# A change to a kernel

A Trainium2 kernel in raw Bass. Each change is traced through the code before it is run; then its result is given, and at the end why.

## The inputs

From the reference program:

~~~python
D_MODEL = 1024
BATCH = 1
SEQ = 1024
DEPTH = 1
CHUNK = 64
N_META = 16
D_CONV = D_MODEL
CONV_W = 3
N_FOX_HEADS = 16
FOX_HEAD_DIM = 64
D_ATT = N_FOX_HEADS * FOX_HEAD_DIM
N_GROUPS = 4
EXPERTS_PER_GROUP = 8
N_EXPERTS = N_GROUPS * EXPERTS_PER_GROUP
TOP_K_IN_GROUP = 2
D_EXPERT = 512
Q_BLOCK = 128
MOE_BLOCK = 128
EPS = 1e-6
SPLIT_SIZES = (D_CONV, D_CONV, D_CONV, D_ATT, D_ATT, D_ATT, N_FOX_HEADS, D_MODEL, D_MODEL)
IN_COLS = sum(SPLIT_SIZES)
kernel_name = "hybrid_conv_fox_hiermoe_block"
_drawn_inputs = setup_inputs
def setup_inputs(seed: int = 0) -> dict:
    key = jax.random.key(seed)
    ks = jax.random.split(key, 24)
    nrm = lambda k, shape, s: jax.random.normal(k, shape, jnp.float32) * s
    Dm = D_MODEL
    return {
        "x": nrm(ks[0], (BATCH, SEQ, Dm), 1.0),
        "meta_tokens": nrm(ks[1], (N_META, Dm), 1.0),
        "norm1_g": 1.0 + nrm(ks[2], (DEPTH, Dm), 0.02),
        "w_in": nrm(ks[3], (DEPTH, Dm, IN_COLS), Dm ** -0.5),
        "b_forget": jax.random.uniform(ks[4], (DEPTH, N_FOX_HEADS), jnp.float32, 1.0, 4.0),
        "conv_w": nrm(ks[5], (DEPTH, CONV_W, D_CONV), CONV_W ** -0.5),
        "w_conv_out": nrm(ks[6], (DEPTH, D_CONV, Dm), D_CONV ** -0.5),
        "q_norm_g": 1.0 + nrm(ks[7], (DEPTH, FOX_HEAD_DIM), 0.02),
        "k_norm_g": 1.0 + nrm(ks[8], (DEPTH, FOX_HEAD_DIM), 0.02),
        "w_att_out": nrm(ks[9], (DEPTH, D_ATT, Dm), D_ATT ** -0.5),
        "w_merge_out": nrm(ks[10], (DEPTH, Dm, Dm), Dm ** -0.5),
        "norm2_g": 1.0 + nrm(ks[11], (DEPTH, Dm), 0.02),
        "w_router_group": nrm(ks[12], (DEPTH, Dm, N_GROUPS), Dm ** -0.5),
        "b_router_group": nrm(ks[13], (DEPTH, N_GROUPS), 0.01),
        "w_router_expert": nrm(ks[14], (DEPTH, Dm, N_EXPERTS), Dm ** -0.5),
        "b_router_expert": nrm(ks[15], (DEPTH, N_EXPERTS), 0.01),
        "w_exp_gate": nrm(ks[16], (DEPTH, N_EXPERTS, Dm, D_EXPERT), Dm ** -0.5),
        "w_exp_up": nrm(ks[17], (DEPTH, N_EXPERTS, Dm, D_EXPERT), Dm ** -0.5),
        "w_exp_down": nrm(ks[18], (DEPTH, N_EXPERTS, D_EXPERT, Dm), D_EXPERT ** -0.5),
    }
def setup_inputs(seed=0):
    import zlib
    import numpy as np
    out = dict(_drawn_inputs(seed))
    spreads = {}
    factors = {'q_norm_g': 5.332, 'k_norm_g': 6.167, 'b_router_group': 5.889, 'b_router_expert': 4.175}
    for name, (base, spread) in spreads.items():
        noise = np.random.default_rng([zlib.crc32(name.encode()), seed]).standard_normal(out[name].shape)
        drawn = base * np.exp(spread * noise) if base else spread * noise
        out[name] = __import__('jax').numpy.asarray(drawn.astype(out[name].dtype))
    for name, factor in factors.items():
        out[name] = (out[name] * factor).astype(out[name].dtype)
    return out
~~~

## The kernel

This version passes the check below. Parts that the changes do not touch are left out, as marked.

~~~python
from contextlib import ExitStack
import concourse.bass as bass
from concourse import mybir
F32 = mybir.dt.float32
F32R = mybir.dt.float32r
BF16 = mybir.dt.bfloat16
I32 = mybir.dt.int32
ALU = mybir.AluOpType
ACT = mybir.ActivationFunctionType
AX = mybir.AxisListType
P = 128
BANK = 512
D = 1024
KT = D // P
SEQ = 1024
NB = SEQ // P
META = 16
L = SEQ + META
H, HD = 16, 64
NG, EPG = 4, 8
NE = NG * EPG
# ... lines 22 to 24 left out
SLOTS = 2 * SEQ
XROWS = SLOTS + P
MAXBLK = SLOTS // P + NE - 1
# ... lines 28 to 33 left out
        self.base = (nc.sbuf_base + 63) // 64 * 64
        self.size = nc.sbuf_top - self.base
    def at(self, name, offset, shape, dtype=F32):
        n = 4
        for s in shape[1:]:
            n *= s
        if dtype == BF16:
            n //= 2
        assert offset + n <= self.size, (name, offset + n, self.size)
        return self.nc.alloc_sbuf_tensor_at(name, shape, dtype, offset=self.base + offset)
def f32(ap):
    return ap.bitcast(F32)
def gate(eng, sem, value, passed):
    eng.wait_ge(sem, value)
    eng.sem_inc(passed, 1)
# ... lines 49 to 52 left out
def norm1(nc, mem, sem, ctx, io, hT):
    h_hi, h_lo = hT
    base = 66560
    x_sb = [mem.at(f"n1_x{i}", base + 4096 * i, [P, D]) for i in range(2)]
    xn = [mem.at(f"n1_xn{i}", base + 8192 + 4096 * i, [P, D]) for i in range(2)]
    g_b = mem.at("n1_g", base + 16384, [P, D])
    sq = mem.at("n1_sq", base + 20480, [P, D])
    stat = mem.at("n1_stat", base + 24576, [P, 8])
    epsc = io["eps"]
    ident = io["ident"]
    pT = [ctx.enter_context(nc.psum_tensor(f"n1_T{i}", [P, KT, P], F32)) for i in range(2)]
    x_in = [sem(f"n1_x_in{i}") for i in range(2)]
    g_in, consts = sem("n1_g_in"), sem("n1_consts")
    squared, rms, recip, xn_done, turned, hi_done, lo_done = (
        sem("n1_" + s) for s in ("squared", "rms", "recip", "xn_done", "turned", "hi", "lo"))
    x_blocks = io["x"].rearrange("b (t p) d -> (b t) p d", p=P)
# ... lines 69 to 72 left out
    with nc.Block() as block:
# ... lines 74 to 97 left out
        def _(act):
            def front(n, s):
                r = rows(n)
                act.wait_ge(x_in[s], 16 * ((n + 2 - s) // 2) if isinstance(n, int) else 8 * (n - s) + 16)
                act.activation(sq[0:r, :], x_sb[s][0:r, :], ACT.Square,
                               accum_out=stat[0:r, s:s + 1]).then_inc(squared, 1)
# ... lines 104 to 107 left out
            def back(n, s):
                r = rows(n)
                act.wait_ge(turned, n + 3)
                act.activation(h_hi[:, :, hcols(n, r)], pT[s][:, :, 0:r], ACT.Copy).then_inc(hi_done, 1)
# ... lines 112 to 124 left out
        def _(dve):
            dve.sem_inc(xn_done, 2)
            dve.sem_inc(recip, 2)
            dve.sem_inc(lo_done, 2)
            def front(n, s):
                r = rows(n)
                dve.wait_ge(rms, n + 1)
                dve.reciprocal(stat[0:r, 4 + s:5 + s], stat[0:r, 2 + s:3 + s]).then_inc(recip, 1)
                dve.wait_ge(recip, n + 3)
                dve.wait_ge(turned, n + 1)
                dve.scalar_tensor_tensor(out=xn[s][0:r, :], in0=x_sb[s][0:r, :],
                                         scalar=stat[0:r, 4 + s:5 + s], in1=g_b[0:r, :],
                                         op0=ALU.mult, op1=ALU.mult).then_inc(xn_done, 1)
# ... lines 138 to 155 left out
        def _(pe):
            pe.sem_inc(turned, 2)
            pe.wait_ge(consts, 3)
            def turn(n, s):
                r = rows(n)
                pe.wait_ge(xn_done, n + 3)
# ... lines 162 to 164 left out
                last.then_inc(turned, 1)
# ... lines 166 to 171 left out
class WeightUnits:
    def __init__(self, mem, sem, name, base, slots):
# ... lines 174 to 180 left out
        self.hi_done, self.lo_done, self.used, self.passed = (
            sem(f"{name}_{s}") for s in ("whi", "wlo", "wused", "passed"))
# ... lines 183 to 195 left out
        last = None
# ... lines 197 to 202 left out
def conv_merge(nc, mem, sem, ctx, io, hT, cT):
    h_hi, h_lo = hT
    conv_hi_sb, conv_lo_sb = cT
    base = 132096
# ... lines 207 to 228 left out
    y0_done, y1_done, conv_hi, conv_lo, fchain, f_out, stored = (
        sem("cm_" + s) for s in ("y0", "y1", "conv_hi", "conv_lo", "fchain", "f_out", "stored"))
    sgb_done, part_done, part_stored, sgb_stored, passed, part_free, sgb_free = (
        sem("cm_" + s) for s in ("sgb", "part", "part_stored", "sgb_stored", "pool_passed", "part_free", "sgb_free"))
    w_in, w_conv = io["w_in"][0], io["w_conv_out"][0]
    with nc.Block() as block:
# ... lines 235 to 249 left out
        def _(pool):
            pool.wait_ge(fchain, 10)
            one_rows = ones[0:H, :].bitcast(F32R)
            for r, c in enumerate((c_hi, c_lo)):
                pool.dma_start(io["qb"][:, HD + r, :], c[:, 0:SEQ]).then_inc(stored, 16)
                pool.dma_start(io["qb"][:, HD + 2 + r, :], one_rows[:, 0:SEQ]).then_inc(stored, 16)
                pool.dma_start(io["kb"][:, HD + r, :], one_rows).then_inc(stored, 16)
            for r, c in enumerate((fa, fx)):
                c = c[:].bitcast(F32R)
                pool.dma_start(io["kb"][:, HD + 2 + r, 0:META], c[:, SEQ:L]).then_inc(stored, 16)
                pool.dma_start(io["kb"][:, HD + 2 + r, META:L], c[:, 0:SEQ]).then_inc(stored, 16)
            with pool.Fori(0, KT) as m:
                gate(pool, part_done, m + 2, passed)
                pool.dma_start(io["part"][bass.ds(m, 1)].rearrange("a p t -> p (a t)"), part[:]).then_inc(part_stored, 16)
                gate(pool, sgb_done, m + 2, passed)
                pool.dma_start(io["sgb"][bass.ds(m, 1)].rearrange("a p t -> p (a t)"), sgb[:]).then_inc(sgb_stored, 16)
# ... lines 266 to 269 left out
            pool.wait_ge(stored, 160)
        @block.scalar
        def _(act):
# ... lines 273 to 283 left out
            with act.Fori(0, KT) as m:
# ... lines 285 to 291 left out
                act.activation(y0[:], z[:, 0:SEQ], ACT.Copy,
                               scale=cw[:, bass.ds(m, 1), 0]).then_inc(y0_done, 1)
                ring.split_hi(act, 3 * m + 4, 1, m + 1)
                act.wait_ge(evac[2], m + 2)
                act.activation(conv_hi_sb[:, bass.ds(m, 1), :], cv[:], ACT.Copy).then_inc(conv_hi, 1)
# ... lines 297 to 404 left out
def qkv(nc, mem, sem, ctx, io, hT):
    h_hi, h_lo = hT
    HPC = BANK // HD
    CT = BANK // P
    base = 66560
# ... lines 410 to 413 left out
    t_hi = mem.at("qk_thi", base, [P, 2, CT, L], F32R)
    t_lo = mem.at("qk_tlo", base + 33280, [P, 2, CT, L], F32R)
# ... lines 416 to 418 left out
    sq = mem.at("qk_sq", base + 12288, [P, BANK])
# ... lines 420 to 423 left out
    ident = io["ident"]
    mm = [ctx.enter_context(nc.psum_tensor(f"qk_mm{i}", [P, BANK], F32)) for i in range(3)]
    pT = [ctx.enter_context(nc.psum_tensor(f"qk_T{i}", [P, CT, P], F32)) for i in range(3)]
# ... lines 427 to 429 left out
    (whi, wlo, w_used, sp_passed, pool_passed, mm_done, sq_done, summed, rms_done,
     rstd_done, freed, turned, t_hi_done, evac, gains_in, gains, stored, v_done, pe_passed) = (sem("qk_" + n) for n in names)
# ... lines 432 to 434 left out
    PASSES = dict(q=(0, 0, NB), k=(2, 2 * NB, NB + 1), v=(4, 2 * NB + 2 * (NB + 1), NB + 1))
# ... lines 436 to 440 left out
        first = t * P if gcol == 2 else META + t * P if t < NB else 0
        return tile[:, bass.ds(c, 1), :, first:first + rows(t)].rearrange("p a ct t -> p (a ct) t")
    with nc.Block() as block:
# ... lines 444 to 458 left out
        def _(pool):
# ... lines 460 to 464 left out
            pool.affine_select(out=eye[:], in_=eye[:], compare_op=ALU.not_equal, fill=1.0, base=0,
                               pattern=[[-1, P]], channel_multiplier=1)
            pool.affine_select(out=mask[:], in_=mask[:], compare_op=ALU.is_ge, fill=NEG, base=0,
                               pattern=[[-1, P]], channel_multiplier=1)
            pool.affine_select(out=maskT[:], in_=maskT[:], compare_op=ALU.is_ge, fill=NEG, base=0,
                               pattern=[[1, P]], channel_multiplier=-1)
            pool.affine_select(out=sel[:], in_=sel[:], compare_op=ALU.is_ge, fill=0.0, base=-MROW,
                               pattern=[[-2, NB]], channel_multiplier=1).then_inc(masks, 1)
            pool.wait_ge(masks, 5)
            pool.affine_select(out=sel[:], in_=sel[:], compare_op=ALU.is_ge, fill=0.0, base=MROW + 1,
                               pattern=[[2, NB]], channel_multiplier=-1)
            for name in ("q", "k"):
                n0, g0, blocks = PASSES[name]
                width = SEQ if name == "q" else L
                with pool.Fori(0, 2) as c:
# ... lines 480 to 482 left out
                    for part, row, tile in places:
                        heads = io[part][:, row:row + HD, :].rearrange("(c ct h) d t -> h c d ct t", c=2, h=2)
                        for h in range(2):
                            pool.dma_start(heads[h, bass.ds(c, 1)].rearrange("a d ct t -> (a d) ct t"),
                                           tile[h * HD:(h + 1) * HD, bass.ds(c, 1), :, 0:width]
                                           .rearrange("p a ct t -> p (a ct) t")).then_inc(stored, 16)
                    if name == "q":
                        pool.wait_ge(stored, 96 * c + 96)
                        pool.sem_inc(t_free, 1)
            pool.wait_ge(stored, 320)
# ... lines 493 to 517 left out
        def _(act):
            def front(g, t):
# ... lines 520 to 522 left out
                act.activation(sq[0:r, :], mm[t % 3][0:r, :], ACT.Square).then_inc(sq_done, 1)
# ... lines 524 to 526 left out
            def back(g, t, c, gcol):
                act.wait_ge(turned, g + (t + 3))
# ... lines 529 to 532 left out
            for gcol, name in ((2, "q"), (1, "k")):
                n0, g0, blocks = PASSES[name]
# ... lines 535 to 546 left out
            n0, g0, blocks = PASSES["v"]
# ... lines 548 to 558 left out
        def _(dve):
# ... lines 560 to 565 left out
            def norm(g, t):
# ... lines 567 to 573 left out
                dve.wait_ge(turned, g + (t + 1))
# ... lines 575 to 585 left out
            for gcol, name in ((2, "q"), (1, "k")):
                n0, g0, blocks = PASSES[name]
# ... lines 588 to 599 left out
        def _(pe):
            pe.sem_inc(w_used, 7)
            pe.sem_inc(turned, 2)
# ... lines 603 to 620 left out
            def turn(g, t):
# ... lines 622 to 629 left out
                last.then_inc(turned, 1)
            for name in ("q", "k"):
                n0, g0, blocks = PASSES[name]
# ... lines 633 to 639 left out
            n0, g0, blocks = PASSES["v"]
# ... lines 641 to 643 left out
def attention(nc, mem, sem, ctx, io, aT):
# ... lines 645 to 648 left out
    base = 65536
    tiles = {}
    for name, rows, cols in (("qa", P, SEQ), ("qb", MROW + MR, SEQ), ("ka", P, L), ("kb", MROW + MR, L)):
# ... lines 652 to 667 left out
    zero = mem.at("at_zero", base + 1408, [P, L])
    ident = io["ident"]
# ... lines 670 to 677 left out
    (consts, rows_done, s_done, max_done, chain, nt_done, m_turned, m_done, st_done,
     exp_done, pv_done, o_done, inverted, divided, o_hi, o_lo, sp_passed, pool_passed, pe_passed) = (sem("at_" + n) for n in names)
# ... lines 680 to 696 left out
        first = max(0, kb - QB * c) if kb < NB else 0
        return slice(P * first, BANK), (META if kb == NB else P), (0 if kb == NB else META + P * kb)
    def at(hp, par, n=0):
        return 2 * NBL * hp + (NBL * par + n)
# ... lines 701 to 704 left out
        first = 2 * (n - FIRST_PIECES)
# ... lines 706 to 713 left out
        head(0, 0, first=True)
# ... lines 715 to 720 left out
    with nc.Block() as block:
        @block.sync
        def _(sp):
            with sp.Fori(0, H // 2) as hp:
                for par in range(2):
                    gate(sp, pv_done, at(hp, par - 1) + CREDIT, sp_passed)
                    v = io["v"][:, bass.ds(hp * P + par * HD, HD)]
                    cols = slice(par * HD, (par + 1) * HD)
                    sp.dma_start(v_sb[par][:, 0:NB, cols], v[0:SEQ].rearrange("(b p) d -> p b d", p=P))\
                      .then_inc(v_in[par], 16)
                    sp.dma_start(v_sb[par][0:META, NB, cols], v[SEQ:L]).then_inc(v_in[par], 16)
# ... lines 732 to 748 left out
        def _(act):
# ... lines 750 to 755 left out
            def exp(hp, par, n):
                c, kb = BLOCKS[n]
                cols, r, _ = geometry(c, kb)
# ... lines 759 to 787 left out
        def _(dve):
            dve.sem_inc(o_lo, 2)
            dve.memset(zero[:], 0.0).then_inc(consts, 1)
# ... lines 791 to 819 left out
            def invert(hp, c, quarter):
                if quarter == 0:
                    dve.wait_ge(o_done, 8 * hp + (2 * c + 6))
                cols = slice(quarter * P, (quarter + 1) * P)
                dve.reciprocal(sums[c][:, cols], sums[c][:, cols]).then_inc(inverted, 1)
# ... lines 825 to 859 left out
        def _(pe):
# ... lines 861 to 877 left out
            def scores(hp, par, n):
                c, kb = BLOCKS[n]
                cols, r, a = geometry(c, kb)
# ... lines 881 to 894 left out
            def values(hp, par, n):
                c, kb = BLOCKS[n]
                cols, r, _ = geometry(c, kb)
# ... lines 898 to 907 left out
            def turn(hp, par):
                pe.wait_ge(nt_done, 2 * hp + (par + 1))
                pe.sem_inc(pe_passed, 1)
                pe.transpose(pm[0:MROW + MR, 0:P], nt[:], ident[:]).then_inc(m_turned, 1)
# ... lines 912 to 929 left out
def merge(nc, mem, sem, ctx, io, aT, mT):
    m_hi, m_lo = mT
    base = 65536
# ... lines 933 to 940 left out
    read, merged_done, hi_done, lo_done = (sem("mg_" + s) for s in ("read", "merged_done", "hi", "lo"))
    halves = [slice(0, BANK), slice(BANK, SEQ)]
    with nc.Block() as block:
        @block.sync
        def _(sp):
            with sp.Fori(0, KT // 2) as i:
                for u in range(2):
                    m = 2 * i + u
                    ring.load(sp, io["w_att_out"][0][:, bass.ds(m * P, P)], m, u)
                    gate(sp, merged_done, m + 1, ring.passed)
                    for dst, src in ((part[u], io["part"]), (sgb[u], io["sgb"])):
                        sp.dma_start(dst[:], src[bass.ds(m, 1)].rearrange("a p t -> p (a t)"))\
                          .then_inc(tiles_in[u], 16)
        @block.scalar
        def _(act):
            def merged_hi(m):
                act.wait_ge(merged_done, m + 3)
                act.activation(m_hi[:, bass.ds(m, 1), :], merged[:].unsqueeze(1), ACT.Copy).then_inc(hi_done, 1)
            ring.split_hi(act, 0, 0, 0)
            with act.Fori(0, KT // 2 - 1) as i:
# ... lines 961 to 967 left out
        def _(dve):
            dve.sem_inc(ring.lo_done, 2)
            dve.sem_inc(merged_done, 2)
            def merged_lo(m, u, use):
# ... lines 972 to 977 left out
                dve.tensor_tensor(m_lo[:, bass.ds(m, 1), :], merged[:].unsqueeze(1),
                                  f32(m_hi[:, bass.ds(m, 1), :]), ALU.subtract).then_inc(lo_done, 1)
            ring.split_lo(dve, 0, 0)
            with dve.Fori(0, KT // 2 - 1) as i:
# ... lines 982 to 988 left out
        def _(pe):
            pe.sem_inc(ring.used, 2)
            with pe.Fori(0, KT // 2) as i:
                for u in range(2):
# ... lines 993 to 1006 stand in the diff
    sq = mem.at("rs_sq", base + 20480, [P, D])
    base += 24576
    wr = mem.at("rs_wr", base, [P, KT, NR])
    wr_hi = mem.at("rs_wrhi", base + 1152, [P, KT, NR], F32R)
    wr_lo = mem.at("rs_wrlo", base + 2304, [P, KT, NR], F32R)
    br = mem.at("rs_br", base + 3456, [P, NR])
    stat = mem.at("rs_stat", base + 3648, [P, 8])
    ident = io["ident"]
    py = [ctx.enter_context(nc.psum_tensor(f"rs_y{i}", [P, D], F32)) for i in range(2)]
# ... lines 1016 to 1024 stand in the diff
    w_o = io["w_merge_out"][0].rearrange("(k p) c -> p k c", p=P)
    with nc.Block() as block:
        @block.sync
        def _(sp):
            for q in range(4):
# ... lines 1030 to 1032 left out
                if q == 0:
                    sp.dma_start(wr[:, :, 0:NG], io["w_router_group"][0].rearrange("(k p) c -> p k c", p=P)).then_inc(consts_in, 16)
                    sp.dma_start(wr[:, :, NG:NR], io["w_router_expert"][0].rearrange("(k p) c -> p k c", p=P)).then_inc(consts_in, 16)
                    sp.dma_start(br[:, 0:NG], io["b_router_group"].partition_broadcast(P)).then_inc(consts_in, 16)
                    sp.dma_start(br[:, NG:NR], io["b_router_expert"].partition_broadcast(P)).then_inc(consts_in, 16)
# ... lines 1038 to 1054 stand in the diff
                if k % 2 == 0:
                    act.wait_ge(raw_in, 8 * k + 16)
                act.activation(w_hi[:, k, :], raw[:, k % 2, :], ACT.Copy).then_inc(whi, 1)
            act.wait_ge(consts_in, 80)
# ... lines 1059 to 1065 stand in the diff
            def back(t):
                act.wait_ge(turned, t + 1)
                if t:
                    act.wait_ge(logits_mm, t)
                act.activation(t_hi[:], pT[:], ACT.Copy).then_inc(thi_done, 1)
# ... lines 1071 to 1076 left out
        def _(dve):
# ... lines 1078 to 1080 left out
            dve.wait_ge(wrhi_done, 1)
            dve.tensor_tensor(wr_lo[:], wr[:], f32(wr_hi[:]), ALU.subtract).then_inc(wrlo_done, 1)
            def front(t):
                dve.wait_ge(y_done, t + 1)
# ... lines 1085 to 1096 stand in the diff
                dve.tensor_tensor(t_lo[:], pT[:], f32(t_hi[:]), ALU.subtract).then_inc(tlo_done, 1)
                dve.wait_ge(logits_mm, t + 1)
                dve.tensor_tensor(logits[:, t, :], pl[:, 0:NR], br[:], ALU.add).then_inc(logits_done, 1)
            front(0)
# ... lines 1101 to 1105 left out
        def _(pe):
            def product(t):
                for k in range(KT):
                    if t == 0:
                        pe.wait_ge(wlo, k + 1)
                    elif k == 0 and t >= 2:
                        pe.wait_ge(x2_done, 2 * t - 2)
                    for c in range(2):
                        cols = slice(c * BANK, (c + 1) * BANK)
                        rows = slice(t * P, (t + 1) * P)
                        last = split3(pe, py[t % 2][:, cols], m_hi[:, k, rows], m_lo[:, k, rows],
                                      w_hi[:, k, cols], w_lo[:, k, cols], k == 0, k == KT - 1)
                last.then_inc(y_done, 1)
            def route(t):
                pe.wait_ge(xn_done, t + 1)
# ... lines 1121 to 1127 stand in the diff
                if t:
                    pe.wait_ge(logits_done, t)
                else:
                    pe.wait_ge(wrlo_done, 1)
                for k in range(KT):
                    last = split3(pe, pl[:, 0:NR], t_hi[:, k, :], t_lo[:, k, :], wr_hi[:, k, :], wr_lo[:, k, :],
                                  k == 0, k == KT - 1)
                last.then_inc(logits_mm, 1)
            product(0)
            for t in range(1, NB):
                product(t)
                if t >= 2:
                    score(t - 2)
                route(t - 1)
# ... lines 1142 to 1148 stand in the diff
        t = mem.at("rt_" + name, offset[0], [P, *shape], dtype)
        n = 4
        for d in shape:
            n *= d
        offset[0] += (n + 31) // 32 * 32
        return t
    jrev4, jrev32, j32 = tile("jrev4", NB, NG), tile("jrev32", NB, NE), tile("j32", NE)
    step128 = tile("step128", NB, NE)
    before, pidx, pidx128 = tile("before", P), tile("pidx", 1), tile("pidx128", 1)
    iot = tile("iot", NB, NE, dtype=I32)
    iot4, iotj, iot8, iotp = (tile("iot4", NB, NG, dtype=I32), tile("iotj", NE, dtype=I32),
                              tile("iot8", NB, NE, dtype=I32), tile("iotp", 1, dtype=I32))
    gmax, gsum, gsel = tile("gmax", NB), tile("gsum", NB), tile("gsel", NB)
    d4, e4, oh4, c4 = (tile(n, NB, NG) for n in ("d4", "e4", "oh4", "c4"))
    lem, lem2, d32, c32, oh1, oh2, both = (tile(n, NB, NE) for n in ("lem", "lem2", "d32", "c32", "oh1", "oh2", "both"))
    m1, m2, dm, em, sel, w1 = (tile(n, NB) for n in ("m1", "m2", "dm", "em", "sel", "w1"))
    tot, pos, hit = tile("tot", NB, NE), tile("pos", NB, NE), tile("hit", NB, NE)
# ... lines 1166 to 1172 stand in the diff
    names = ("chain", "consts", "iotas", "d4_done", "e4_done", "dm_done", "em_done", "both_done", "ranked", "tab_done",
             "tab_stored", "tab_in", "zeroed")
    (chain, consts, iotas, d4_done, e4_done, dm_done, em_done, both_done, ranked, tab_done,
     tab_stored, tab_in, zeroed) = (sem("rt_" + n) for n in names)
    lg, le = logits[:, :, 0:NG], logits[:, :, NG:NG + NE]
    def wide(ap, n):
        return ap.unsqueeze(2).to_broadcast([P, ap.shape[1], n])
    with nc.Block() as block:
# ... lines 1181 to 1187 stand in the diff
            sp.dma_start(table[:], io["tab"].rearrange("(o p) c -> o (p c)", o=1)).then_inc(tab_in, 16)
            sp.wait_ge(tab_in, 16)
            sp.wait_ge(zeroed, 16)
        @block.gpsimd
        def _(pool):
            pool.iota(iot[:], pattern=[[0, NB], [-1, NE]], base=NE, channel_multiplier=0).then_inc(iotas, 1)
            pool.iota(iot4[:], pattern=[[0, NB], [-1, NG]], base=NG, channel_multiplier=0).then_inc(iotas, 1)
# ... lines 1195 to 1201 stand in the diff
                               pattern=[[1, P]], channel_multiplier=-1).then_inc(iotas, 1)
        @block.scalar
        def _(act):
# ... lines 1205 to 1209 left out
        def _(dve):
# ... lines 1211 to 1215 left out
            dve.wait_ge(iotas, 7)
# ... lines 1217 to 1247 left out
            link(dve.reciprocal(weights[:, 0, :], w1[:]))
            link(dve.tensor_tensor(weights[:, 1, :], weights[:, 0, :], em[:], ALU.mult))
# ... lines 1250 to 1263 left out
            link(dve.tensor_copy(dest[:], destf[:]))
# ... lines 1265 to 1284 left out
        @block.tensor
        def _(pe):
            pe.wait_ge(both_done, 1)
# ... lines 1288 to 1299 stand in the diff
    x_sb = mem.at("ex_x", base, [P, D])
    y_sb = mem.at("ex_y", base + 4096, [P, D])
    h_hi = mem.at("ex_hhi", base + 8192, [P, KE, P], F32R)
# ... lines 1303 to 1305 left out
    ident = io["ident"]
    p_gate, p_up = (ctx.enter_context(nc.psum_tensor("ex_p" + n, [P, DE], F32)) for n in ("gate", "up"))
    p_y = ctx.enter_context(nc.psum_tensor("ex_py", [P, D], F32))
    p_xT = ctx.enter_context(nc.psum_tensor("ex_pxT", [P, KT, P], F32))
    p_hT = ctx.enter_context(nc.psum_tensor("ex_phT", [P, KE, P], F32))
# ... lines 1311 to 1320 stand in the diff
    def order(unit, b, last=False):
        if unit != DOWN and isinstance(b, int) and b == 0:
            return 2 * unit
        return 6 * b + (4 if last else (-2, 0, 8)[unit])
    def entry(eng, b, column, most):
        at = slice(4 * b + column, 4 * b + column + 1) if isinstance(b, int) else bass.ds(4 * b + column, 1)
        return eng.value_load(table[0:1, at], min_val=0, max_val=most)
    def move_rows(eng, b, dma):
        n = entry(eng, b, 3, P)
        with eng.If(n < 65):
            dma(64)
        with eng.Else():
            with eng.If(n < 81):
                dma(80)
            with eng.Else():
                with eng.If(n < 97):
                    dma(96)
                with eng.Else():
                    dma(P)
    def blocks(eng):
        return eng.value_load(table[0:1, 2:3], min_val=SLOTS // P - 2, max_val=MAXBLK - 2) + 2
# ... lines 1342 to 1352 stand in the diff
                        before = order(unit, 0) if isinstance(b, int) and b == 1 else order(unit, b - 1)
                        gate(sp, wlo, before + s + 1, passed)
                    w = io[("w_exp_gate", "w_exp_up", "w_exp_down")[unit]][0][bass.ds(e, 1)]
                    w = w.rearrange("o (s k p) c -> s p (o k) c", s=2, p=P)[s]
                    dst = raw[2 * unit + s][:].rearrange("p (k c) -> p k c", c=D if unit == DOWN else DE)
                    sp.dma_start(dst, w).then_inc(raw_in[2 * unit + s], 16)
            n = blocks(sp)
            e = entry(sp, 0, 0, NE - 1)
            load(GATE, 0, e)
            load(UP, 0, e)
            load(DOWN, 0, e)
# ... lines 1364 to 1399 stand in the diff
                done = products[unit][1]
                for s in range(2):
                    act.wait_ge(raw_in[2 * unit + s], 16 * b + 16)
# ... lines 1403 to 1406 left out
            def x_split(b):
                act.wait_ge(x_turned, b + 1)
                act.activation(x_hi[:], p_xT[:], ACT.Copy).then_inc(xhi_done, 1)
            def y_out(b):
                act.wait_ge(down_done, b + 1)
                act.wait_ge(y_free, b + 1)
                act.activation(y_sb[:, 0:BANK], p_y[:, 0:BANK], ACT.Copy).then_inc(y0_done, 1)
# ... lines 1414 to 1418 left out
            n = blocks(act)
# ... lines 1420 to 1424 left out
            def step(b, first=False):
                split(GATE, b)
                if not first:
                    y_out(b - 2)
                split(UP, b)
                act.wait_ge(h_turned, b)
                act.activation(h_hi[:], p_hT[:], ACT.Copy).then_inc(hhi_done, 1)
                silu(b)
                split(DOWN, b - 1, first)
                x_split(b + 1)
            step(1, first=True)
            with act.Fori(2, n) as b:
                step(b)
# ... lines 1438 to 1443 left out
        def _(dve):
            def split(unit, b, last=False):
                for s in range(2):
                    dve.wait_ge(whi, order(unit, b, last) + (s + 1))
                    cols = slice(s * HALF, (s + 1) * HALF)
# ... lines 1449 to 1462 left out
            def y_out(b):
                dve.wait_ge(down_done, b + 1)
                dve.wait_ge(y_free, b + 1)
                dve.tensor_copy(y_sb[:, BANK:D], p_y[:, BANK:D]).then_inc(y1_done, 1)
            n = blocks(dve)
            dve.memset(x_sb[:], 0.0).then_inc(x_clear, 1)
# ... lines 1469 to 1472 left out
            def step(b, first=False):
                hidden(b - 1, first)
                split(GATE, b)
                if not first:
                    y_out(b - 2)
                split(UP, b)
                h_split(b - 1)
                split(DOWN, b - 1)
                x_split(b + 1)
# ... lines 1482 to 1490 left out
        def _(pe):
            def product(unit, b, x, outs, final=False):
                kt = KE if unit == DOWN else KT
                for k in range(kt):
                    if k % (kt // 2) == 0:
                        pe.wait_ge(wlo, order(unit, b, final) + (2 * k // kt + 1))
                    for i, out in enumerate(outs):
                        cols = slice((k * len(outs) + i) * BANK, (k * len(outs) + i + 1) * BANK)
# ... lines 1499 to 1501 left out
            def turn_x(b):
                pe.wait_ge(x_in, 16 * b + 16)
# ... lines 1504 to 1507 left out
                last.then_inc(x_turned, 1)
# ... lines 1509 to 1529 left out
            def step(b, first=False):
                gate_product(b)
                turn_h(b - 1)
                product(UP, b, (x_hi, x_lo), [p_up[:]])
                turn_x(b + 1)
                down_product(b - 1, first)
            step(1, first=True)
            with pe.Fori(2, n) as b:
                step(b)
            turn_h(n - 1)
            down_product(n - 1, final=True)
def combine(nc, mem, sem, ctx, io, dest, weights, x2):
    y = [mem.at(f"cb_y{c}", 32768 * c, [P, NB, D]) for c in range(2)]
    half_done, done, out_stored = (sem("cb_" + n) for n in ("half", "done", "out_stored"))
    y_in = [sem(f"cb_y_in{b}") for b in range(NB)]
    with nc.Block() as block:
        @block.sync
        def _(sp):
            for b in range(NB):
                sp.wait_ge(done, b + 1)
                sp.dma_start(io["out"][0][b * P:(b + 1) * P, :], x2[:, b, :]).then_inc(out_stored, 16)
            sp.wait_ge(out_stored, 16 * NB)
        @block.gpsimd
        def _(pool):
            for b in range(NB):
                for c in range(2):
                    pool.indirect_dma_start(y[c][:, b, :], None, io["ys"][0:SLOTS, :],
                                            bass.IndirectOffsetOnAxis(ap=dest[:, c, b:b + 1], axis=0)).then_inc(y_in[b], 16)
        @block.vector
        def _(dve):
            for b in range(NB):
                dve.wait_ge(y_in[b], 32)
                dve.scalar_tensor_tensor(out=x2[:, b, :], in0=y[0][:, b, :], scalar=weights[:, 0, b:b + 1],
                                         in1=x2[:, b, :], op0=ALU.mult, op1=ALU.add).then_inc(half_done, 1)
                dve.wait_ge(half_done, b + 1)
                dve.scalar_tensor_tensor(out=x2[:, b, :], in0=y[1][:, b, :], scalar=weights[:, 1, b:b + 1],
                                         in1=x2[:, b, :], op0=ALU.mult, op1=ALU.add).then_inc(done, 1)
def program(nc, io, upto=99):
    mem = Memory(nc)
# ... lines 1569 to 1575 stand in the diff
    with ExitStack() as ctx:
        retired = ExitStack()
        first = []
        def sem(name):
            return ctx.enter_context(nc.semaphore(name))
        def early_sem(name):
            if name.endswith("stored"):
                return sem(name)
            first.append(retired.enter_context(nc.semaphore(name)))
            return first[-1]
        io["ident"] = mem.at("ident", mem.size - 512, [P, P])
# ... lines 1587 to 1613 left out
            return
        m_hi = mem.at("m_hi", 142336, [P, KT, SEQ], F32R)
        m_lo = mem.at("m_lo", 175104, [P, KT, SEQ], F32R)
        with ExitStack() as c:
# ... lines 1618 to 1640 stand in the diff
            combine(nc, mem, sem, c, io, dest, weights, x2)
_INS = ['x', 'meta_tokens', 'norm1_g', 'w_in', 'b_forget', 'conv_w', 'w_conv_out', 'q_norm_g', 'k_norm_g',
        'w_att_out', 'w_merge_out', 'norm2_g', 'w_router_group', 'b_router_group', 'w_router_expert',
        'b_router_expert', 'w_exp_gate', 'w_exp_up', 'w_exp_down']
def kernel(**inputs):
# ... lines 1646 to 1650 left out
    arrays, io = {}, {}
    for name in _INS:
        a = _np.ascontiguousarray(inputs[name])
        arrays[f"in_{name}_dram"] = a
        io[name] = nc.dram_tensor(f"in_{name}_dram", a.shape, _mybir.dt.from_np(a.dtype), kind="ExternalInput").ap()
    io["out"] = nc.dram_tensor("out_0_dram", (1, 1024, 1024), F32, kind="ExternalOutput").ap()
# ... lines 1657 to 1659 left out
~~~

## The check

Each version is built for the chip and then run in the instruction-level simulator with its race detector on. The run must end, and the outputs must be finite and agree with the reference within bounds. A version can fail by a data race, a semaphore race, a deadlock, NaN or inf, wrong values, a read of memory that it has not written, or a refusal by the build. The simulator fills memory that was never written with NaN and refuses most reads of bytes that still belong to an earlier tile.

## Change 1, to the kernel above

~~~diff
--- before.py
+++ after.py
@@ -993,14 +993,14 @@
                     m = 2 * i + u
                     pe.wait_ge(merged_done, m + 1)
                     ring.product(pe, m, u, aT, [out[u][:, c] for c in halves], halves)
-def residual(nc, mem, sem, ctx, io, mT, x2n, logits, retired):
+def residual(nc, mem, sem, ctx, io, mT, x2, logits, retired):
     m_hi, m_lo = mT
     NR = NG + NE
     raw = mem.at("rs_raw", 0, [P, KT // 4, D])
     w_hi = mem.at("rs_whi", 8192, [P, KT, D], F32R)
     w_lo = mem.at("rs_wlo", 40960, [P, KT, D], F32R)
     base = 106496
-    x_sb = [mem.at(f"rs_x{i}", base + 4096 * i, [P, D]) for i in range(2)]
+    xn = [mem.at(f"rs_xn{i}", base + 4096 * i, [P, D]) for i in range(2)]
     g_b = mem.at("rs_g", base + 8192, [P, D])
     t_hi = mem.at("rs_thi", base + 12288, [P, KT, P], F32R)
     t_lo = mem.at("rs_tlo", base + 16384, [P, KT, P], F32R)
@@ -1016,9 +1016,9 @@
     pT = ctx.enter_context(nc.psum_tensor("rs_T", [P, KT, P], F32))
     pl = ctx.enter_context(nc.psum_tensor("rs_l", [P, BANK], F32))
     names = ("raw_in", "consts_in", "whi", "wlo", "y_done", "x2_done", "squared", "rms", "recip", "xn_done",
-             "turned", "t_hi", "t_lo", "logits_mm", "logits_done", "x2_stored", "wr_hi", "wr_lo")
+             "turned", "t_hi", "t_lo", "logits_mm", "logits_done", "xn_stored", "wr_hi", "wr_lo")
     (raw_in, consts_in, whi, wlo, y_done, x2_done, squared, rms, recip, xn_done,
-     turned, thi_done, tlo_done, logits_mm, logits_done, x2_stored, wrhi_done, wrlo_done) = (
+     turned, thi_done, tlo_done, logits_mm, logits_done, xn_stored, wrhi_done, wrlo_done) = (
         sem("rs_" + n) for n in names)
     x_in = [sem(f"rs_x_in{i}") for i in range(2)]
     x_blocks = io["x"].rearrange("b (t p) d -> (b t) p d", p=P)
@@ -1038,17 +1038,16 @@
                     sp.dma_start(g_b[:], io["norm2_g"].partition_broadcast(P)).then_inc(consts_in, 16)
             for t in range(NB):
                 if t >= 2:
-                    sp.wait_ge(x2_stored, 16 * (t - 1))
-                    sp.wait_ge(xn_done, t - 1)
-                sp.dma_start(x_sb[t % 2][:], x_blocks[t]).then_inc(x_in[t % 2], 16)
+                    sp.wait_ge(x2_done, 2 * t - 2)
+                sp.dma_start(x2[:, t, :], x_blocks[t]).then_inc(x_in[t % 2], 16)
         @block.gpsimd
         def _(pool):
             for s in retired:
                 pool.sem_clear(s)
             for t in range(NB):
-                pool.wait_ge(x2_done, 2 * t + 2)
-                pool.dma_start(io["x2"][t * P:(t + 1) * P, :], x_sb[t % 2][:]).then_inc(x2_stored, 16)
-                pool.wait_ge(x2_stored, 16 * t + 16)
+                pool.wait_ge(xn_done, t + 1)
+                pool.dma_start(io["xn"][t * P:(t + 1) * P, :], xn[t % 2][:]).then_inc(xn_stored, 16)
+                pool.wait_ge(xn_stored, 16 * t + 16)
         @block.scalar
         def _(act):
             for k in range(KT):
@@ -1059,7 +1058,7 @@
             act.activation(wr_hi[:], wr[:], ACT.Copy).then_inc(wrhi_done, 1)
             def front(t):
                 act.wait_ge(x2_done, 2 * t + 2)
-                act.activation(sq[:], x_sb[t % 2][:], ACT.Square, accum_out=stat[:, 0:1]).then_inc(squared, 1)
+                act.activation(sq[:], x2[:, t, :], ACT.Square, accum_out=stat[:, 0:1]).then_inc(squared, 1)
                 act.wait_ge(squared, t + 1)
                 act.activation(stat[:, 2:3], stat[:, 0:1], ACT.Sqrt, scale=1.0 / D,
                                bias=io["eps"][:]).then_inc(rms, 1)
@@ -1085,12 +1084,15 @@
                 dve.wait_ge(x_in[t % 2], 16 * (t // 2) + 16)
                 for c in range(2):
                     cols = slice(c * BANK, (c + 1) * BANK)
-                    dve.tensor_tensor(x_sb[t % 2][:, cols], py[t % 2][:, cols], x_sb[t % 2][:, cols],
+                    dve.tensor_tensor(x2[:, t, cols], py[t % 2][:, cols], x2[:, t, cols],
                                       ALU.add).then_inc(x2_done, 1)
                 dve.wait_ge(rms, t + 1)
                 dve.reciprocal(stat[:, 4:5], stat[:, 2:3]).then_inc(recip, 1)
                 dve.wait_ge(recip, t + 1)
-                dve.scalar_tensor_tensor(out=x2n[:, t, :], in0=x_sb[t % 2][:], scalar=stat[:, 4:5], in1=g_b[:],
+                if t >= 2:
+                    dve.wait_ge(turned, t - 1)
+                    dve.wait_ge(xn_stored, 16 * (t - 1))
+                dve.scalar_tensor_tensor(out=xn[t % 2][:], in0=x2[:, t, :], scalar=stat[:, 4:5], in1=g_b[:],
                                          op0=ALU.mult, op1=ALU.mult).then_inc(xn_done, 1)
             def back(t):
                 dve.wait_ge(thi_done, t + 1)
@@ -1121,7 +1123,7 @@
                 if t:
                     pe.wait_ge(tlo_done, t)
                 for k in range(KT):
-                    last = pe.transpose(pT[:, k, :], x2n[:, t, k * P:(k + 1) * P], ident[:])
+                    last = pe.transpose(pT[:, k, :], xn[t % 2][:, k * P:(k + 1) * P], ident[:])
                 last.then_inc(turned, 1)
             def score(t):
                 pe.wait_ge(tlo_done, t + 1)
@@ -1142,7 +1144,7 @@
             score(NB - 2)
             route(NB - 1)
             score(NB - 1)
-def route(nc, mem, sem, ctx, io, logits, dest, weights, table):
+def route(nc, mem, sem, ctx, io, logits, dest, weights, table, ids):
     W = 2 ** 100
     offset = [0]
     def tile(name, *shape, dtype=F32):
@@ -1166,7 +1168,7 @@
     pre = tile("pre", NB + 1, NE)
     inc, start, nblk, bend, bst, lo, ind, rowv = (tile(n, NE) for n in ("inc", "start", "nblk", "bend", "bst", "lo", "ind", "rowv"))
     destf, tabf, tabi = tile("destf", 2, NB), tile("tabf", 4), tile("tabi", 4, dtype=I32)
-    zero = tile("zero", D)
+    zero = tile("zero", 1, dtype=I32)
     ones = io["onesp"]
     p_rank = ctx.enter_context(nc.psum_tensor("rt_rank", [P, BANK], F32))
     p_tot = ctx.enter_context(nc.psum_tensor("rt_tot", [P, BANK], F32))
@@ -1181,7 +1183,7 @@
         @block.sync
         def _(sp):
             sp.wait_ge(iotas, 7)
-            sp.dma_start(io["xs"][SLOTS:XROWS, :], zero[:]).then_inc(zeroed, 16)
+            sp.dma_start(io["tokens"][SLOTS:XROWS, :], zero[:]).then_inc(zeroed, 16)
             sp.wait_ge(tab_done, 1)
             sp.dma_start(io["tab"], tabi[:]).then_inc(tab_stored, 16)
             sp.wait_ge(tab_stored, 16)
@@ -1195,7 +1197,8 @@
             pool.iota(iotj[:], pattern=[[1, NE]], base=0, channel_multiplier=0).then_inc(iotas, 1)
             pool.iota(iot8[:], pattern=[[P, NB], [0, NE]], base=0, channel_multiplier=0).then_inc(iotas, 1)
             pool.iota(iotp[:], pattern=[[0, 1]], base=0, channel_multiplier=1).then_inc(iotas, 1)
-            pool.memset(zero[:], 0.0).then_inc(iotas, 1)
+            pool.memset(zero[:], 0).then_inc(iotas, 1)
+            pool.iota(ids[:], pattern=[[P, NB]], base=0, channel_multiplier=1)
             pool.memset(before[:], 1.0).then_inc(consts, 1)
             pool.wait_ge(consts, 1)
             pool.affine_select(out=before[:], in_=before[:], compare_op=ALU.is_gt, fill=0.0, base=0,
@@ -1288,12 +1291,13 @@
             rhs = both[:].rearrange("p b e -> p (b e)")
             pe.matmul(p_rank[:, 0:NB * NE], before[:], rhs, start=True, stop=True)
             pe.matmul(p_tot[:, 0:NB * NE], ones[:, 0:P], rhs, start=True, stop=True).then_inc(ranked, 1)
-def experts(nc, mem, sem, ctx, io, x2n, dest, table, x2):
+def experts(nc, mem, sem, ctx, io, dest, table, ids):
     HALF = KT // 2 * DE
     raw = [mem.at(f"ex_raw{i}", 4 * HALF * i, [P, HALF]) for i in range(6)]
     unit_at = [49152, *(106496 + 16384 * i for i in range(5))]
     w_hi = [mem.at(f"ex_whi{i}", unit_at[i], [P, 2 * HALF], F32R) for i in range(3)]
     w_lo = [mem.at(f"ex_wlo{i}", unit_at[3 + i], [P, 2 * HALF], F32R) for i in range(3)]
+    slot_token = mem.at("ex_slot_token", 204800, [P, 1], I32)
     x_hi = mem.at("ex_xhi", 65536, [P, KT, P], F32R)
     x_lo = mem.at("ex_xlo", 69632, [P, KT, P], F32R)
     base = 106496 + 16384 * 5
@@ -1311,10 +1315,10 @@
     raw_in = [sem(f"ex_raw_in{i}") for i in range(6)]
     names = ("x_in", "whi", "wlo", "gate_done", "up_done", "down_done", "x_turned", "x_hi", "x_lo", "silu_done",
              "h_done", "h_turned", "h_hi", "h_lo", "y0_done", "y1_done", "stored", "y_free", "passed", "pool_passed",
-             "scattered", "x2_in", "x_clear")
+             "scattered", "token_in", "x_clear")
     (x_in, whi, wlo, gate_done, up_done, down_done, x_turned, xhi_done, xlo_done, silu_done,
      h_done, h_turned, hhi_done, hlo_done, y0_done, y1_done, stored, y_free, passed, pool_passed,
-     scattered, x2_in, x_clear) = (
+     scattered, token_in, x_clear) = (
         sem("ex_" + n) for n in names)
     GATE, UP, DOWN = 0, 1, 2
     products = ((GATE, gate_done), (UP, up_done), (DOWN, down_done))
@@ -1342,11 +1346,6 @@
     with nc.Block() as block:
         @block.sync
         def _(sp):
-            def load_x(b):
-                row = entry(sp, b, 1, SLOTS)
-                if not (isinstance(b, int) and b == 0):
-                    gate(sp, x_turned, b, passed)
-                move_rows(sp, b, lambda n: sp.dma_start(x_sb[0:n, :], io["xs"][bass.ds(row, n), :]).then_inc(x_in, 16))
             def load(unit, b, e):
                 for s in range(2):
                     if not (isinstance(b, int) and b == 0):
@@ -1364,36 +1363,46 @@
             e = entry(sp, 1, 0, NE - 1)
             load(GATE, 1, e)
             load(UP, 1, e)
-            sp.wait_ge(x_clear, 1)
-            sp.wait_ge(scattered, 16 * 2 * NB)
-            for b in range(3):
-                load_x(b)
-            def step(b):
+            with sp.Fori(2, n) as b:
                 e = entry(sp, b, 0, NE - 1)
                 load(GATE, b, e)
                 load(UP, b, e)
-                load_x(b + 1)
                 load(DOWN, b - 1, entry(sp, b - 1, 0, NE - 1))
-            with sp.Fori(2, n) as b:
-                step(b)
             load(DOWN, n - 1, entry(sp, n - 1, 0, NE - 1))
-            sp.dma_start(x2[:], io["x2"].rearrange("(b p) d -> p b d", p=P)).then_inc(x2_in, 16)
-            sp.wait_ge(x2_in, 16)
         @block.gpsimd
         def _(pool):
-            for b in range(NB):
+            for t in range(NB):
                 for c in range(2):
-                    pool.indirect_dma_start(io["xs"], bass.IndirectOffsetOnAxis(ap=dest[:, c, b:b + 1], axis=0),
-                                            x2n[:, b, :], None).then_inc(scattered, 16)
+                    pool.indirect_dma_start(io["tokens"], bass.IndirectOffsetOnAxis(ap=dest[:, c, t:t + 1], axis=0),
+                                            ids[:, t:t + 1], None).then_inc(scattered, 16)
             pool.sem_inc(y_free, 1)
-            n = blocks(pool)
-            with pool.Fori(0, n) as b:
+            pool.wait_ge(scattered, 16 * 2 * NB)
+            pool.wait_ge(x_clear, 1)
+            def load_x(b):
+                first = entry(pool, b, 1, SLOTS)
+                if not (isinstance(b, int) and b == 0):
+                    gate(pool, x_turned, b, pool_passed)
+                pool.dma_start(slot_token[:], io["tokens"][bass.ds(first, P), :]).then_inc(token_in, 16)
+                pool.wait_ge(token_in, 16 * b + 16)
+                move_rows(pool, b, lambda n: pool.indirect_dma_start(
+                    x_sb[0:n, :], None, io["xn"],
+                    bass.IndirectOffsetOnAxis(ap=slot_token[0:n, :], axis=0)).then_inc(x_in, 16))
+            def store_y(b):
                 row = entry(pool, b, 1, SLOTS)
                 gate(pool, y0_done, b + 1, pool_passed)
                 gate(pool, y1_done, b + 1, pool_passed)
-                move_rows(pool, b, lambda n: pool.dma_start(io["ys"][bass.ds(row, n), :], y_sb[0:n, :]).then_inc(stored, 16))
+                move_rows(pool, b, lambda n: pool.dma_start(io["ys"][bass.ds(row, n), :], y_sb[0:n, :])
+                          .then_inc(stored, 16))
                 pool.wait_ge(stored, 16 * b + 16)
                 pool.sem_inc(y_free, 1)
+            n = blocks(pool)
+            for b in range(3):
+                load_x(b)
+            with pool.Fori(2, n) as b:
+                load_x(b + 1)
+                store_y(b - 2)
+            store_y(n - 2)
+            store_y(n - 1)
         @block.scalar
         def _(act):
             def split(unit, b, first=False):
@@ -1569,7 +1578,8 @@
     for name, rows, cols in (("qa", P, SEQ), ("qb", HD + 4, SEQ), ("ka", HD, L), ("kb", HD + 4, L)):
         io[name] = nc.dram_tensor(name + "_scratch", [H, rows, cols], F32R).ap()
     scratch = dict(v=[L, D], part=[KT, P, SEQ], sgb=[KT, P, SEQ],
-                   x2=[SEQ, D], xs=[XROWS, D], ys=[XROWS, D])
+                   xn=[SEQ, D], ys=[XROWS, D])
+    io["tokens"] = nc.dram_tensor("tokens_scratch", [XROWS, 1], I32).ap()
     io["tab"] = nc.dram_tensor("tab_scratch", [P, 4], I32).ap()
     for name, shape in scratch.items():
         io[name] = nc.dram_tensor(name + "_scratch", shape, F32).ap()
@@ -1618,23 +1628,23 @@
             merge(nc, mem, sem, c, io, (a_hi, a_lo), (m_hi, m_lo))
         if upto < 5:
             return
-        x2n = mem.at("x2n", 73728, [P, NB, D])
+        x2 = mem.at("x2", 73728, [P, NB, D])
         logits = mem.at("logits", 140800, [P, NB, NG + NE])
         with ExitStack() as c:
-            residual(nc, mem, sem, c, io, (m_hi, m_lo), x2n, logits, first)
+            residual(nc, mem, sem, c, io, (m_hi, m_lo), x2, logits, first)
         retired.close()
         if upto < 6:
             return
         dest = mem.at("dest", 207872, [P, 2, NB], I32)
         weights = mem.at("weights", 207936, [P, 2, NB])
         table = mem.at("table", 205824, [1, 4 * P], I32)
+        ids = mem.at("ids", 207872 - 4 * NB, [P, NB], I32)
         with ExitStack() as c:
-            route(nc, mem, sem, c, io, logits, dest, weights, table)
+            route(nc, mem, sem, c, io, logits, dest, weights, table, ids)
         if upto < 7:
             return
-        x2 = mem.at("x2", 73728, [P, NB, D])
         with ExitStack() as c:
-            experts(nc, mem, sem, c, io, x2n, dest, table, x2)
+            experts(nc, mem, sem, c, io, dest, table, ids)
         if upto < 8:
             return
         with ExitStack() as c:
~~~

### Trace

1. The diff, hunk by hunk.
 - `residual`: `x_sb` becomes two `xn` buffers at 106496 and 110592. `x2` [P,8,1024] at 73728 receives the x blocks. `x2_stored` becomes `xn_stored`.
 - `residual` sync, gpsimd, scalar, vector and tensor: the loads go to `x2[:, t, :]`, the store goes to `io["xn"]`, and DVE adds in place and writes `xn[t % 2]` after two new waits. The transposes read `xn[t % 2]`.
 - `route`: `zero` shrinks to an I32 [P,1] and fills `io["tokens"][SLOTS:XROWS]`. A new `iota` writes `ids`.
 - `experts`: new `slot_token` at 204800. SP loses `load_x` and the x2 reload. Pool scatters ids, loads tokens, gathers xn and stores y.
 - `program`: `xs` and the DRAM `x2` go; `xn` and `tokens` come. `ids` is placed at `207872 - 4 * NB`.

2. Does `x2` collide inside `residual`? It spans 73728 to 73728+32768 = 106496. `w_lo` starts at 40960 and is 32768 long, so it ends at 73728. The `xn` buffers start at 106496. The edges touch and do not cross.

3. Loads of x. For t=0 and 1 SP issues at once, on `x_in[0]` and `x_in[1]`. For t=2 it waits `x2_done` ≥ 2, which needs DVE past `x_in[0]` ≥ 16, so only one DMA is in flight per semaphore. At t=7 the wait is 12, the adds of t=5, the previous user of `x_in[1]`. DVE at t=7 waits 16*3+16 = 64, four loads. No slot of `x2` is reused, so the lost wait on `xn_done` protected only the old ring of two.

4. Reuse of `xn`. At t=2 DVE waits `turned` ≥ 1 and `xn_stored` ≥ 16; at t=7 it waits 6 and 96. These cover the transposes and the store of block t-2. Could the new wait on `turned` lock against PE? PE runs `route(t - 2)` in its iteration t-1, before `product(t)`, and `front(t)` already needs `y_done` t+1 from that product. Pool stores block t after `xn_done` t+1 and waits `xn_stored` 16t+16. No cycle is formed.

5. Operands of the changed DVE instructions: the add takes one PSUM input, `py`, and one SBUF input, `x2`; the scaled write reads `x2` and `g_b` from partition 0. Both are legal, since the PSUM page of the Trainium skill limits VectorE to one PSUM tensor input.

6. Gather side in `experts`. `load_x(0)` has no gate. `load_x(1)` waits `x_turned` ≥ 1, and `load_x(2)` waits 2. In the loop at b=2, `load_x(3)` waits 3, which PE step 1 gives by `turn_x(2)`. Is `slot_token` overwritten while a gather reads it? `turn_x(b)` waits `x_in` 16b+16, so `x_turned` b means gather b-1 has landed. The token load is then waited by `token_in` 16b+16 before the next gather. That buffer is safe. PE's first turns are in left-out lines.

7. Store side. `store_y(0)` at b=2 needs `y0_done` and `y1_done` ≥ 1, from `y_out(0)` in step 2 of ACT and DVE, which needs `down_done` 1 from PE step 1. None of this needs `load_x(4)`, which Pool reaches only in trip b=3. After the loop ends at b=n-1, whose store is n-3, `store_y(n - 2)` and `store_y(n - 1)` complete the sequence. The interleaving shows no deadlock.

8. DRAM writers: the 32 scatters into `io["tokens"]` are waited by `scattered` ≥ 256 before the first token load (2 * NB = 16 scatters of 16 make 256, so the count is 16 scatters, not 32). The tail of `tokens`, 128 rows, is zeroed in `route` with `zeroed` waited. Every row below SLOTS is a destination of one slot, 8*2*128 = 2048. `io["xn"]` was stored and waited in `residual`.

9. Where does `ids` live? `table` is `mem.at("table", 205824, [1, 4 * P], I32)`: 512 elements of 4 bytes, 2048 bytes, so 205824 to 207872. `ids` starts at 207872 - 32 = 207840 and is [P, 8] I32, 32 bytes, so 207840 to 207872. The two share 32 bytes on partition 0: `table[0, 504:512]` is `ids[0, 0:8]`. `dest` starts at 207872 and is clear.

10. Are those table bytes written? `sp.dma_start(table[:], io["tab"].rearrange(...))` copies the whole [128, 4] table, 512 values, though at most MAXBLK = 47 blocks use it. Rows 126 and 127 therefore land on `ids[0, 0:8]`. The table's readers use column 4b+3, at most near 191, so they never meet the clash.

11. Which write comes last? Pool issues the `ids` iota before the `memset` of `before` and the `affine_select` that raises `iotas` to 7. The PSUM page of the Trainium skill calls GpSimd's queue strict FIFO. Its GPSIMD page warns that consecutive Pool instructions are no barrier between Q7 cores, but each core serves its own partitions in order and a semaphore fires after all eight finish. DVE and SP wait `iotas` ≥ 7, and the table load also follows `tab_done` and `tab_stored`. So iota comes first and the table last, in order: a race finding does not follow.

12. Effect. In `experts`, Pool scatters `ids[:, t:t + 1]`. Partition 0 should give token 128t: 0, 128, ..., 896. It gives instead row 126's four columns for t=0..3 and row 127's for t=4..7: expert, first row, block count less 2, row count. Column 2 is at most 45 and column 0 at most 31, so t=2, 4 and 6 certainly differ from 256, 512 and 768. Their slots gather other tokens' rows, while `combine` still reads them for tokens 256, 512 and 768.

13. Could the bad id leave `xn`? Column 1 of an unused block is formed in left-out lines; if it reached 1024 or more, the gather would go out of bounds. That is not shown. Overlapping allocations alone are not refused: the earlier kernel placed both `x2n` and `x2` at 73728. The bytes are written, so no NaN fill is read.

14. Weighing. The semaphore flow closes throughout. The overlap of `ids` with the tail of `table` is certain on every schedule and routes several tokens' expert inputs from wrong rows, with finite results. The forecast is wrong values, with an out-of-bounds gather as the lesser possibility.

Verdict before the run: it gives wrong values (chance of passing: 4 in 100).

### Result

The version read memory that it had not written, or went out of bounds.

~~~text
RuntimeError: Attempt to read data for sbuf tensor ids_6952 (id: 125) accessed memory that's potentially conflicting with
  - table_6951 (line 43, 
~~~

## Trying a fix

Steps 9 to 11 found it: ids_6952 at 207840 to 207872 lies on the tail of table_6951, written later, so reading ids in the scatter is refused; the message is cut at "line 43,". A repair needs 32 free bytes from route through experts, here just below table.

~~~diff
--- before.py
+++ after.py
@@ -1639,5 +1639,5 @@
         weights = mem.at("weights", 207936, [P, 2, NB])
         table = mem.at("table", 205824, [1, 4 * P], I32)
-        ids = mem.at("ids", 207872 - 4 * NB, [P, NB], I32)
+        ids = mem.at("ids", 205824 - 4 * NB, [P, NB], I32)
         with ExitStack() as c:
             route(nc, mem, sem, c, io, logits, dest, weights, table, ids)
~~~

ids now spans 205792 to 205824 and ends where table starts. m_lo, which covered those bytes, is last read in residual, before route writes ids. slot_token ends at 204804. The left-out hidden tiles of experts likely end at 204800, judging by where slot_token starts. The remaining risk is a second fault in the token scatter or gather, which the refused read had hidden; the semaphore counts recount cleanly. Chance of passing: 86 in 100.

The patched version passed the check.

The run confirms that moving `ids` to 205792 to 205824 ends the refused read and that nothing behind it fails the check; the patched version was not run on a chip. The patch cures the fault, since the token ids now keep their own bytes, and it gives up nothing of the change. The scatter as the refused read was inferred from the only printed reader. The forecast's end of the `experts` tiles at 204800 was a guess at left-out lines.

## Why change 1 failed

The deciding rule is the check's own: most reads of bytes that hold another tile's data are refused, whatever the values. Before the change no `ids` tile existed, and no other printed tile that was still to be read had those last 32 bytes when `table` was loaded.

A chip would very likely be harmed too. By the code, the DMA replaces partition 0's token ids after they were written, and no printed line rewrites them. Runs on a chip: not run.

The trace in hindsight. Steps 9 to 11 found the overlap and the order of the writes correctly. Step 13 drew the wrong conclusion: "Overlapping allocations alone are not refused" and "The bytes are written, so no NaN fill is read" do not show that the read is allowed, and step 14's "finite results" and its forecast of wrong values fall with that. Step 13 weighed the allocation, unwritten bytes and the bounds of the gather, but not who last wrote the bytes, while the check also "refuses most reads of bytes that still belong to an earlier tile".

The precedent it used does not carry over. In the earlier kernel `x2` was loaded over `x2n`, and in the printed lines only `x2` was read from then on. Here `table` is written over `ids`, and `ids` is read afterwards. Comparing the last writer with the next reader's name would have given the refused read, most likely at the scatter, before any output exists.

Step 12 also overstates: "certainly" rests on `value_load` limits for the rows that are read, but no printed line reads rows 126 and 127 as table entries, and their contents are computed in left-out lines. The out-of-bounds gather feared in step 13 depends on the same overlap, so the patched version does not have it.

To carry over. When a change places a tile at a hand-computed offset, add up the byte ranges of its neighbours on the shared partitions. If one overlaps, compare the tile that last wrote the bytes with the tile named in the next read, since where they differ this check refuses most such reads before wrong values can appear.
